# A change to a kernel

A Trainium2 kernel in Tile. Each change is traced through the code before it is run; then its result is given, and at the end why.

## The inputs

From the reference program:

~~~python
D_MODEL = 2048
BATCH = 1
SEQ = 512
DEPTH = 1
CHUNK = 64
N_MIXERS = 2
N_RWKV = (DEPTH + N_MIXERS - 1) // N_MIXERS
N_MAMBA = DEPTH // N_MIXERS
RWKV_HEAD = 64
RWKV_HEADS = D_MODEL // RWKV_HEAD
LORA_DECAY = 96
LORA_ICLR = 96
LORA_VALUE = 64
LORA_GATE = 256
GN_EPS = 64e-5
SSM_INNER = 2 * D_MODEL
SSM_HEAD = 64
SSM_HEADS = SSM_INNER // SSM_HEAD
SSM_GROUPS = 8
SSM_HPG = SSM_HEADS // SSM_GROUPS
SSM_STATE = 128
SSM_CONV = 4
SSM_BC = SSM_GROUPS * SSM_STATE
SSM_CONV_DIM = SSM_INNER + 2 * SSM_BC
SSM_PROJ = SSM_INNER + SSM_CONV_DIM + SSM_HEADS
FFN_HIDDEN = 5504
FFN_CONV = 3
RMS_EPS = 1e-6
N_MOD = 6
kernel_name = "rwkv7_mamba2_convffn_sandwich_adaln_trunk"
~~~

The reference program's inputs, by name, type and shape:

~~~text
x: float32 [1, 512, 2048]
c: float32 [1, 2048]
ada_w: float32 [2048, 12288]
ada_b: float32 [12288]
ada_table: float32 [1, 12288]
norm_mix_pre: float32 [1, 2048]
norm_mix_post: float32 [1, 2048]
norm_ffn_pre: float32 [1, 2048]
norm_ffn_post: float32 [1, 2048]
rwkv_mu: float32 [1, 6, 2048]
rwkv_w_rkv: float32 [1, 3, 2048, 2048]
rwkv_w0: float32 [1, 2048]
rwkv_w1: float32 [1, 2048, 96]
rwkv_w2: float32 [1, 96, 2048]
rwkv_a0: float32 [1, 2048]
rwkv_a1: float32 [1, 2048, 96]
rwkv_a2: float32 [1, 96, 2048]
rwkv_v0: float32 [0, 2048]
rwkv_v1: float32 [0, 2048, 64]
rwkv_v2: float32 [0, 64, 2048]
rwkv_g1: float32 [1, 2048, 256]
rwkv_g2: float32 [1, 256, 2048]
rwkv_k_k: float32 [1, 2048]
rwkv_k_a: float32 [1, 2048]
rwkv_r_k: float32 [1, 32, 64]
rwkv_ln_w: float32 [1, 2048]
rwkv_ln_b: float32 [1, 2048]
rwkv_w_o: float32 [1, 2048, 2048]
ssm_w_in: float32 [0, 2048, 10304]
ssm_conv_w: float32 [0, 4, 6144]
ssm_conv_b: float32 [0, 6144]
ssm_dt_bias: float32 [0, 64]
ssm_a_log: float32 [0, 64]
ssm_d: float32 [0, 64]
ssm_norm: float32 [0, 4096]
ssm_w_out: float32 [0, 4096, 2048]
ffn_w_in: float32 [1, 2048, 11008]
ffn_conv_w: float32 [1, 3, 11008]
ffn_conv_b: float32 [1, 11008]
ffn_w_out: float32 [1, 5504, 2048]
~~~

## The kernel

This version passes the check below. Parts that the changes do not touch are left out, as marked.

~~~python
from contextlib import ExitStack, nullcontext
import numpy as np
import concourse.bacc as bacc
import concourse.bass as bass
import concourse.tile as tile
from concourse import mybir
from concourse.bass_utils import run_bass_kernel_spmd
F32 = mybir.dt.float32
F32R = mybir.dt.float32r
AF = mybir.ActivationFunctionType
ALU = mybir.AluOpType
T = 512
P = 128
HD = 64
NC = T // HD
CH = 8
NL, NF = 4, 3
HS = (slice(0, T // 2), slice(T // 2, T))
ALL = slice(0, T)
KAPPA = float(np.exp(-0.5))
RMS_EPS = 1e-6
GN_EPS = 64e-5
VEC_D = ["b0", "b1", "b2", "b3", "b4", "b5", "t0", "t1", "t2", "t3", "t4", "t5", "npre", "npost", "fpre", "fpost",
         "mu0", "mu1", "mu2", "mu3", "mu4", "mu5", "w0", "a0", "kk", "ka", "rk", "lnw", "lnb", "c"]
VI = {n: i for i, n in enumerate(VEC_D)}
class Cfg:
    def __init__(self, D, F, LW, LA, LG):
        self.D, self.F, self.LW, self.LA, self.LG = D, F, LW, LA, LG
        self.KT = D // P
        self.FT = F // P
        self.GT = LG // P
        self.units = plan(self)
        self.nchunks = -(-len(self.units) // CH)
def out_passes(kt):
    sizes = []
    while kt:
        sizes.append(min(kt, 6 if kt > 4 else 4))
        kt -= sizes[-1]
    return sizes
def plan(g):
    KT, FT, GT = g.KT, g.FT, g.GT
    u = []
    nv0 = min(3, KT - 2) if KT > 2 else 0
    for kt in range(KT):
        u += [("w1", kt, 0), ("a1", kt, 0)] + [("g1", kt, j) for j in range(GT)]
        u += [("v", kt, b) for b in range(nv0)]
    for b in range(nv0, KT - 2):
        u += [("v", kt, b) for kt in range(KT)]
    u += [("v", kt, b) for kt in range(KT) for b in (KT - 2, KT - 1)]
    for b in range(KT - 2):
        u += [("k", kt, b) for kt in range(KT // 2)] + [("w2", 0, b), ("a2", 0, b)]
        u += [("k", kt, b) for kt in range(KT // 2, KT)]
    u += [(n, 0, KT - 2) for n in ("w2", "a2")]
    u += [("k", kt, b) for kt in range(KT) for b in (KT - 2, KT - 1)]
    u += [(n, 0, KT - 1) for n in ("w2", "a2")]
    for b in range(KT):
        u += [("r", kt, b) for kt in range(KT)]
        if b:
            u += [("g2", j, b - 1) for j in range(GT)]
    u += [("g2", j, KT - 1) for j in range(GT)]
    w0 = min(6, KT // 2)
    u += [("wo", kt, b) for b in (0, 1) for kt in range(w0)]
    u += [("wo", kt, b) for kt in range(w0, KT) for b in (0, 1)]
    for b in range(2, KT - NL):
        u += [("wo", kt, b) for kt in range(KT)]
    for _ in range(2):
        u += [("wo", kt, b) for b in range(KT - NL, KT) for kt in range(KT)]
    for _ in range(2):
        u += [("fi", kt, q * FT + j) for kt in range(KT) for j in range(NF) for q in (0, 1)]
    for j in range(NF, FT):
        u += [("fi", kt, q * FT + j) for q in (0, 1) for kt in range(KT)]
    b0 = 0
    for n in out_passes(KT):
        for _ in range(1 if b0 + n < KT else 2):
            u += [("fo", f, b) for f in range(FT) for b in range(b0, b0 + n)]
        b0 += n
    return u
def consts():
    i = np.arange(P)
    col = {}
    parts = []
    def add(name, a):
        col[name] = (sum(p.shape[1] for p in parts), a.shape[1])
        parts.append(a.astype(np.float32))
    h, m = i // HD, i % HD
    j = np.arange(HD)
    add("id64", (m[:, None] == j[None]).astype(np.float32))
    add("bo", (h[:, None] == h[None]).astype(np.float32))
    add("bo64", (h[:, None] == h[None]) / 64.0)
    add("cen", np.eye(P) - (h[:, None] == h[None]) / 64.0)
    strict = (j[None] < m[:, None]).astype(np.float32)
    add("m1", np.concatenate([strict, np.ones((P, HD)), strict], 1))
    incl = (m[:, None] <= j[None]).astype(np.float32)
    one = np.ones((P, HD), np.float32)
    hA = (h == 0)[:, None]
    add("m2", np.concatenate([np.where(hA, one, incl), np.where(hA, incl, one)], 1))
    add("mq0", np.concatenate([np.where(hA, one, incl), one], 1))
    add("mq1", np.concatenate([one, np.where(hA, incl, one)], 1))
    sc = np.ones((P, T), np.float32)
    sc[:, ::HD] = 0
    add("scan", sc)
    add("sel", (i % 32 == 0).astype(np.float32)[:, None])
    return np.concatenate(parts, 1), col
CONST, CCOL = consts()
def body(ctx, tc, g, ap):
    nc = tc.nc
    KT, FT, GT, D = g.KT, g.FT, g.GT, g.D
    V, S, G, PE = nc.vector, nc.scalar, nc.gpsimd, nc.tensor
    PSUM, DRAM = bass.MemoryType.PSUM, bass.MemoryType.DRAM
    cp = ctx.enter_context(tc.tile_pool(name="cp", bufs=1))
    wp = ctx.enter_context(tc.tile_pool(name="wp", bufs=1))
    pp = ctx.enter_context(tc.tile_pool(name="pp", bufs=1, space=PSUM))
    dp = ctx.enter_context(tc.tile_pool(name="dp", bufs=1, space=DRAM))
    def bank(i, shape=(P, T)):
        return pp.tile(list(shape), F32, tag=f"b{i}", name=f"bk{i}")
    def dram(name, shape):
        return dp.tile(list(shape), F32, tag=name, name=name)
    vec = cp.tile([P, len(VEC_D), KT], F32, name="vec")
    S.dma_start(vec, ap["vec"])
    fvec = cp.tile([P, 4, 2 * FT], F32, name="fvec")
    S.dma_start(fvec, ap["fvec"])
    ones = cp.tile([P, P], F32, name="ones")
    V.memset(ones, 1.0)
    def vc(name, kt):
        return vec[:, VI[name], kt:kt + 1]
    eps_r = cp.tile([P, 1], F32, name="eps_r")
    V.memset(eps_r, RMS_EPS)
    eps_g = cp.tile([P, 1], F32, name="eps_g")
    V.memset(eps_g, GN_EPS)
    bt = cp.tile([P, 6, KT], F32, name="bt")
    V.tensor_tensor(bt, vec[:, 0:6, :], vec[:, 6:12, :], ALU.add)
    oka = cp.tile([P, KT], F32, name="oka")
    V.tensor_scalar(oka, vec[:, VI["ka"], :], -1.0, 1.0, ALU.mult, ALU.add)
    csig = cp.tile([P, KT], F32, name="csig")
    S.activation(csig, vec[:, VI["c"], :], AF.Sigmoid)
    cs = cp.tile([P, KT], F32, name="cs")
    V.tensor_tensor(cs, csig, vec[:, VI["c"], :], ALU.mult)
    shm = cp.tile([P, KT], F32, name="shm")
    sm = cp.tile([P, KT], F32, name="sm")
    mods = {q: cp.tile([P, KT], F32, name=f"mod{q}") for q in (2, 3, 4, 5)}
    wst = {"load": 0, "split": 0, "use": 0, "raw": {}, "half": {}}
    def w_load():
        c = wst["load"]
        if c >= g.nchunks:
            return
        r = wp.tile([P, CH * P], F32, tag="wr", name="wr", bufs=3)
        nc.sync.dma_start(r, ap["w"][c])
        wst["raw"][c] = r
        wst["load"] = c + 1
    def w_split():
# ... lines 151 to 156 left out
        hi = wp.tile([P, n], F32R, tag="wh", name="wh", bufs=4)
        lo = wp.tile([P, n], F32R, tag="wl", name="wl", bufs=4)
# ... lines 159 to 162 left out
    def unit(*key):
        i = wst["use"]
        assert g.units[i] == key, (i, g.units[i], key)
        h = i // (CH // 2)
        while wst["load"] < min(g.nchunks, h // 2 + 3):
            w_load()
        while wst["split"] <= min(2 * g.nchunks - 1, h + 2):
            w_split()
        hi, lo = wst["half"][h]
        o = (i % (CH // 2)) * P
        wst["use"] = i + 1
        return hi[:, o:o + P], lo[:, o:o + P]
    sides, fast = [], []
    nt = [0]
    def tick():
        nt[0] += 1
        for s in list(sides):
            for _ in range(2 if s in fast and nt[0] % 2 else 1):
                if next(s, "end") == "end":
                    sides.remove(s)
                    break
    def drain(*gens):
        while any(s in sides for s in gens):
            tick()
    def mm3(out, key, x, start, stop, m=P, kp=P, cs=ALL):
        wh, wl = unit(*key)
        xh, xl = x
        PE.matmul(out[:, cs], wh[0:kp, 0:m], xh[0:kp, cs], start=start, stop=False)
        PE.matmul(out[:, cs], wh[0:kp, 0:m], xl[0:kp, cs], start=False, stop=False)
        PE.matmul(out[:, cs], wl[0:kp, 0:m], xh[0:kp, cs], start=False, stop=stop)
        tick()
    def split(pool, src, tag, bufs, parts=P, tagl=None):
        hi = pool.tile([P, T], F32R, tag=tag + "h", name=tag + "h", bufs=bufs)
        lo = pool.tile([P, T], F32R, tag=tag + "l", name=tag + "l", bufs=bufs)
        S.copy(hi[0:parts], src)
        V.tensor_tensor(lo[0:parts], src, hi[0:parts].bitcast(F32), ALU.subtract)
        return hi, lo
    def rstd(pool, acc, b, name):
        ps = bank(b)
        PE.matmul(ps, ones, acc, start=True, stop=True)
        return rstd_of(pool, ps, name)
    def rstd_of(pool, ps, name):
        r = pool.tile([P, T], F32, tag=name, name=name)
        S.activation(r, ps, AF.Ln, bias=eps_r, scale=1.0 / D)
        S.activation(r, r, AF.Exp, scale=-0.5)
        return r
    def exps(after, *acts):
        with tc.issue_after(after.ins):
            last = S.preload_act_table_set("natural_log_exp_and_others")
        for a in acts:
            with tc.issue_after(last.ins):
                last = S.activation(*a[0], **a[1])
        return last
    XB = KT + 1
    xp = ctx.enter_context(tc.tile_pool(name="xp", bufs=1))
    early = ExitStack()
    kp_ = early.enter_context(tc.tile_pool(name="kcp", bufs=1))
    cst = kp_.tile([P, CONST.shape[1]], F32, name="cst")
    S.dma_start(cst, ap["cst"])
    def K(name):
        o, n = CCOL[name]
        return cst[:, o:o + n]
    lp = early.enter_context(tc.tile_pool(name="lp", bufs=1))
# ... lines 226 to 231 left out
    d_y = [dram(f"d_y{i}", (P, T)) for i in range(KT)]
    d_x1 = [dram(f"d_x1{i}", (P, T)) for i in range(KT)]
    hp_stack = ExitStack()
    hp = hp_stack.enter_context(tc.tile_pool(name="hp", bufs=1))
    h_t = [hp.tile([P, T + 1], F32, tag=f"h{k}", name=f"h{k}") for k in range(KT)]
    s1 = ExitStack()
    sp = s1.enter_context(tc.tile_pool(name="sp", bufs=1))
    crep = sp.tile([P, KT, 32], F32, name="crep")
    V.tensor_copy(crep, cs.unsqueeze(2).to_broadcast([P, KT, 32]))
    ada_q = {}
    def ada_load(kt):
        if kt < KT:
            hs = []
            hk = -(-KT // 2)
            for q in range(0, KT, hk):
                t = sp.tile([P, hk, 2 * P], F32, tag="ada", name="ada", bufs=3)
                n = min(hk, KT - q)
                nc.sync.dma_start(t[:, 0:n], ap["ada1"][kt, :, q:q + n])
                hs += [t[:, i] for i in range(n)]
            ada_q[kt] = hs
    acc = sp.tile([P, T], F32, name="acc")
    for kt in range(KT):
# ... lines 254 to 256 left out
    for kt in range(KT):
# ... lines 258 to 260 left out
        else:
            sq = sp.tile([P, T], F32, tag="xn", name="sq", bufs=3)
# ... lines 263 to 265 left out
    def gemv(kt):
        if kt >= KT:
            return
        ps = bank(7)
        rows = ada_q.pop(kt)
        for q in range(KT):
            j = q % 4
            PE.matmul(ps[32 * j:32 * j + 32, 0:2 * P], crep[:, q], rows[q], start=q < 4, stop=q >= KT - 4)
        ev = sp.tile([P, 2 * P], F32, tag="ev", name="ev", bufs=2)
        n = min(4, KT) * 32
        S.copy(ev[0:n], ps[0:n, 0:2 * P])
        ada_q[("ev", kt)] = (ev, n)
    def gsel(kt):
        if kt >= KT:
            return
        ev, n = ada_q.pop(("ev", kt))
        ps = bank(7)
        for q in range(2):
            PE.matmul(ps[:, q:q + 1], ev[0:n, q * P:(q + 1) * P], K("sel")[0:n], start=True, stop=True)
        V.tensor_tensor(shm[:, kt:kt + 1], ps[:, 0:1], bt[:, 0, kt:kt + 1], ALU.add)
        V.tensor_tensor(sm[:, kt:kt + 1], ps[:, 1:2], bt[:, 1, kt:kt + 1], ALU.add)
        V.tensor_scalar(sm[:, kt:kt + 1], sm[:, kt:kt + 1], 1.0, vc("npre", kt), ALU.add, ALU.mult)
    def hslot():
        return (xp.tile([P, T], F32R, tag="xh", name="xh", bufs=XB), xp.tile([P, T], F32R, tag="xl", name="xl", bufs=XB))
    def split_to(hl, src):
        S.copy(hl[0], src)
        V.tensor_tensor(hl[1], src, hl[0].bitcast(F32), ALU.subtract)
        return hl
# ... lines 294 to 298 left out
    def pre(kt):
        if kt >= KT:
            return
        h = h_t[kt]
        xn = sp.tile([P, T], F32, tag="xn", name="xn", bufs=3)
        G.tensor_tensor(xn, h[:, 1:T + 1], rs1, ALU.mult)
        V.memset(h[:, 0:1], 0.0)
        S.activation(h[:, 1:T + 1], xn, AF.Identity, bias=shm[:, kt:kt + 1], scale=sm[:, kt:kt + 1])
        xxs[kt] = sp.tile([P, T], F32, tag="xx", name="xx", bufs=2)
        G.tensor_tensor(xxs[kt], h[:, 0:T], h[:, 1:T + 1], ALU.subtract)
# ... lines 309 to 313 left out
    for kt in range(KT):
# ... lines 315 to 317 left out
        def mixed(m):
            t = sp.tile([P, T], F32, tag="xm", name="xm", bufs=4)
            V.scalar_tensor_tensor(t, xx, vc(f"mu{m}", kt), h[:, 1:T + 1], ALU.mult, ALU.add)
            return t
# ... lines 322 to 334 left out
    for src, n, fn, dst in [(lbank[0], g.LW, AF.Tanh, d_th), (lbank[1], g.LA, AF.Copy, d_al)] + [
            (lbank[2 + j], P, AF.Sigmoid, d_sg[j]) for j in range(GT)]:
        t = sp.tile([P, T], F32, tag="xm", name="lr", bufs=4)
# ... lines 338 to 340 left out
    def ada_jobs(pool, vis, bk, pace, KS=2, bufs=2, eng=None, extra=0):
        eng = eng or V
        QC = min(512, D)
        nb = QC // P
        todo = [(vi, q, k0) for vi in vis for q in range(D // QC) for k0 in range(0, KT, KS)]
        got = {}
        done = []
        def fetch(i):
            if i < len(todo):
                vi, q, k0 = todo[i]
                got[i] = pool.tile([P, KS, QC], F32, tag="js", name="js", bufs=bufs)
                (G if eng is G else nc.sync).dma_start(got[i], ap["ada2"][vi - 2, q, :, k0:k0 + KS])
        def finish():
            vi, q, a = done.pop()
            ps = bank(bk)
            for b in range(nb):
                PE.matmul(ps[:, b:b + 1], a[:, b * P:(b + 1) * P], ones[:, 0:1], start=True, stop=True)
                yield
            V.tensor_tensor(mods[vi][:, q * nb:(q + 1) * nb], ps[:, 0:nb], bt[:, vi, q * nb:(q + 1) * nb], ALU.add)
        for i in range(bufs):
            fetch(i)
        yield
        t = 0
        for n, (vi, q, k0) in enumerate(todo):
            if k0 == 0:
                a = pool.tile([P, QC], F32, tag="ja", name="ja", bufs=1)
            w = got.pop(n)
            for i in range(KS):
                k = k0 + i
                if k == 0:
                    eng.tensor_scalar(a, w[:, i], cs[:, k:k + 1], None, ALU.mult)
                elif eng is G:
                    G.tensor_scalar(w[:, i], w[:, i], cs[:, k:k + 1], None, ALU.mult)
                    G.tensor_tensor(a, a, w[:, i], ALU.add)
                else:
                    eng.scalar_tensor_tensor(a, w[:, i], cs[:, k:k + 1], a, ALU.mult, ALU.add)
                if i == KS - 1:
                    fetch(n + bufs)
                if k0 >= KT // 2 and done:
                    yield from finish()
                t += 1
                yield
                if t % pace[0] < pace[1]:
                    yield
                for _ in range(extra):
                    yield
            if k0 + KS >= KT:
                done.append((vi, q, a))
        for _ in range(6):
            yield
        yield from finish()
    vp_stack = ExitStack()
    vp = vp_stack.enter_context(tc.tile_pool(name="vp", bufs=1))
    def v_out(ps, b):
        vs = vp.tile([P, T], F32, tag="vs", name="vs", bufs=2)
        S.copy(vs, ps)
        G.dma_start(d_v[b], vs)
        yield
        tp = bank(2 + b % 2)
        for q in range(T // P):
            PE.matmul(tp[:, q * P:(q + 1) * P], vs[:, q * P:(q + 1) * P], K("cen"), start=True, stop=True)
        vt = vp.tile([P, T // P, P], F32, tag="vt", name="vt", bufs=2)
        V.tensor_copy(vt, tp.rearrange("p (q c) -> p q c", c=P))
        G.dma_start(d_vt[b].rearrange("(q p) c -> p q c", p=P), vt)
        yield
    def x_rest():
        for kt in range(KT):
            h = h_t[kt]
            xx = vp.tile([P, T], F32, tag="xx", name="xx", bufs=2)
            V.tensor_tensor(xx, h[:, 0:T], h[:, 1:T + 1], ALU.subtract)
            for m, d in ((1, d_xk), (0, d_xr)):
                t = vp.tile([P, T], F32, tag=f"xm{m}", name="xm", bufs=2)
                V.scalar_tensor_tensor(t, xx, vc(f"mu{m}", kt), h[:, 1:T + 1], ALU.mult, ALU.add)
                G.dma_start(d[kt], t)
                yield
    xrest = x_rest()
    sides.append(xrest)
    jobs = ada_jobs(vp, (4,), 7, (4, 1), 1)
# ... lines 419 to 421 left out
    sides += vouts
    def kinner(name, b, x, ps, cs=ALL):
        for kt in range(KT):
            mm3(ps, (name, kt, b), x[kt], kt == 0, kt == KT - 1, cs=cs)
        return ps
    for b in range(nv0, KT - 2):
        ps = kinner("v", b, xv, bank(b % 2))
# ... lines 429 to 435 left out
    def next_x(dst, x, kt):
        t = lp.tile([P, T], F32, tag="rl", name="rl", bufs=3)
        nc.sync.dma_start(t, dst[kt])
        x[kt] = split_to(hslot(), t)
    def kouter(name, blocks, banks, x, after=None):
        ps = [bank(b) for b in banks]
        for kt in range(KT):
            for i, b in enumerate(blocks):
                mm3(ps[i], (name, kt, b), x[kt], kt == 0, kt == KT - 1)
            if after:
                after(kt)
        return ps
# ... lines 448 to 453 left out
        for _ in o:
# ... lines 455 to 458 left out
    lop = early.enter_context(tc.tile_pool(name="lop", bufs=1))
    ip = early.enter_context(tc.tile_pool(name="ip", bufs=1))
    sc = early.enter_context(tc.tile_pool(name="sc", bufs=1))
    ss_stack = ExitStack()
    pool_of = [ss_stack.enter_context(tc.tile_pool(name="scn1", bufs=1))]
    def c2(tag, bufs=1, shape=(P, NC, HD)):
        return pool_of[0].tile(list(shape), F32, tag=tag, name=tag, bufs=bufs)
    BND = [c2(f"bnd{i}", 1, (P, NC, 3, HD)) for i in range(2)]
    AB = c2("Ab", 1, (P, NC, P))
# ... lines 468 to 470 left out
    def lasting(tag, shape):
        return sc.tile(list(shape), F32, tag=tag, name=tag)
    TT, BH = lasting("tt", (P, NC, P)), lasting("bh", (P, NC, P))
    RI = lasting("ri", (P, 2, NC, HD))
    LH = [lasting(f"lh{i}", (P, NC, P)) for i in range(2)]
    RH = [lasting(f"rh{i}", (P, 2, NC, HD)) for i in range(2)]
    def fixed_parts():
        V.memset(TT, 0.0)
        yield
        V.memset(BH, 0.0)
        for i, hv in enumerate(HV):
            idb = K("id64")[hv].unsqueeze(1).to_broadcast([HD, NC, HD])
            yield
            V.tensor_copy(LH[i][hv, :, i * HD:i * HD + HD], idb)
            yield
            V.tensor_copy(RH[i][hv, 1 - i], idb)
            yield
            V.tensor_copy(RI[hv, 1 - i], idb)
    fixed = fixed_parts()
    lor = {}
    def lora_load(name, d, n):
        t = lp.tile([P, T], F32, tag="rl", name="rl", bufs=3)
        nc.sync.dma_start(t[0:n], d[0:n])
        lor[name] = split(lop, t[0:n], "lo" + name[-1], 1, n)
    lora_load("w0", d_th, g.LW)
    lora_load("w1", d_al, g.LA)
    d_bnd = [dram(f"d_bnd{i}", (P, NC, 3, HD)) for i in range(KT)]
# ... lines 498 to 500 left out
    BP = 4 if KT % 4 == 0 else 2
    NB = KT // BP
    BLK = BP * 32
    d_tn = [dram(f"d_tn{i}", (BP, 2, 2, NC, 32, 32)) for i in range(NB)]
    d_tt = [dram(f"d_tt{i}", (BP, 2, 2, NC, 32, 32)) for i in range(NB)]
    HV = (slice(0, HD), slice(HD, P))
    def flat(t):
        return t.rearrange("p c i -> p (c i)")
    prior = []
    def stage1(p, kps, zps):
        kf = kps
        sw = c2("sw")
# ... lines 513 to 517 left out
        sq = c2("sq")
# ... lines 519 to 525 left out
        E = c2("v", 2, (P, NC, HD + 1))
        V.memset(E[:, :, 0:1], 1.0)
        yield
        Ei = c2("Ei")
# ... lines 530 to 532 left out
        rs = c2("sq")
        V.tensor_scalar(flat(rs), ssp, 1e-24, None, ALU.max)
        yield
        with tc.issue_after(ei.ins):
            S.activation(rs, rs, AF.Ln)
            prior[:] = [S.activation(rs, rs, AF.Exp, scale=-0.5)]
        kp = c2("kp")
        V.tensor_tensor(flat(kp), flat(f), kf, ALU.mult)
        G.dma_start(d_kp[p], kp)
        G.dma_start(d_e[p], E[:, :, 1:HD + 1])
        bnd = BND[p % 2]
        yield
        kk = c2("kkn")
        V.scalar_tensor_tensor(flat(kk), kf, vc("kk", p), flat(rs), ALU.mult, ALU.mult)
        for i, hv in enumerate(HV):
            V.tensor_tensor(bnd[hv, :, 2 - 2 * i], kp[hv], Ei[hv], ALU.mult)
        yield
        for i, hv in enumerate(HV):
            V.scalar_tensor_tensor(AB[hv, :, HD - i * HD:P - i * HD], kk[hv], -1.0, E[hv, :, 0:HD], ALU.mult, ALU.mult)
        b = c2("cs")
        V.tensor_tensor(flat(b), flat(kk), flat(a), ALU.mult)
        for i, hv in enumerate(HV):
            V.tensor_tensor(bnd[hv, :, 2 * i], b[hv], Ei[hv], ALU.mult)
        G.dma_start(d_bnd[p], bnd)
# ... lines 557 to 566 left out
    def inverse(n):
        A = ip.tile([P, 32, 32], F32, tag="ia", name="ia")
        X = ip.tile([P, 32, 32], F32, tag="ix", name="ix")
        t = ip.tile([P, 32 * 8 + 16], F32, tag="it", name="it")
        for _ in range(8):
# ... lines 572 to 583 left out
        for _ in range(8):
# ... lines 585 to 596 left out
        yield
    def load_a(p):
        n, q = p // BP, p % BP
        rhs = c2("rhs", 1, (P, NC, P))
        ab = c2("sw", 1, (P, NC, 32))
        for i, hv in enumerate(HV):
            nc.sync.dma_start(rhs[hv], d_gs[p][hv, :, HD * i:HD * i + P])
            o = 2 * HD * (1 - i)
            nc.sync.dma_start(ab[i * HD + 32:i * HD + 64], d_gs[p][i * HD + 32:i * HD + 64, :, o:o + 32])
        tn = c2("tn", 1, (P, NC, 32))
        for h in range(2):
            nc.sync.dma_start(tn[h * HD:h * HD + 32], d_tn[n][q, h, 0].rearrange("c i j -> i c j"))
            for d in range(2):
                o = h * HD + d * 32
                nc.sync.dma_start(TT[o:o + 32, :, o:o + 32], d_tt[n][q, h, d].rearrange("c i j -> i c j"))
        return rhs, ab, tn
    def load_b(p):
        for i, hv in enumerate(HV):
            nc.sync.dma_start(BH[hv, :, HD - i * HD:P - i * HD], d_bnd[p][hv, :, 2 * i])
        E = c2("Ei")
        nc.sync.dma_start(E, d_e[p])
        kp = c2("kp")
        nc.sync.dma_start(kp, d_kp[p])
        return E, kp
    def load_v(p, h):
        t = svs[h] = c2(f"sv{h}", 1, (P, NC // 2, 2, HD))
        vt = d_vt[p][h * T // 2:(h + 1) * T // 2].rearrange("(c t) (h i) -> h t c i", t=HD, i=HD)
        nc.sync.dma_start(t[HD:P, :, 0], vt[0])
        nc.sync.dma_start(t[0:HD, :, 1], vt[1])
        if h == 0:
            V.memset(t[0:HD, 0, 0], 0.0)
            V.memset(t[HD:P, 0, 1], 0.0)
    def solve(p):
        rhs, ab, tn = ld_a.pop(p)
        up = bank(3, (P, NC, 32))
        us = c2("us", 1, (P, NC, 32))
        for c in range(NC):
            for h in range(2):
                lo = slice(h * HD + 32, h * HD + 64)
                PE.matmul(up[h * HD:h * HD + 32, c], ab[lo, c], TT[lo, c, lo], start=True, stop=True)
        S.copy(us[0:32], up[0:32])
        S.copy(us[64:96], up[64:96])
        yield
        yield
        wz = bank(3, (P, NC, 32))
        for c in range(NC):
            for h in range(2):
                hi = slice(h * HD, h * HD + 32)
                PE.matmul(wz[hi, c], tn[hi, c], us[hi, c], start=True, stop=True)
        V.tensor_copy(TT[0:32, :, 32:64], wz[0:32])
        V.tensor_copy(TT[64:96, :, 96:128], wz[64:96])
        yield
        yield
        for c0 in (0, 4):
            hb = bank(4 if c0 else 3, (P, 4, P))
            for c in range(c0, c0 + 4):
                PE.matmul(hb[:, c - c0], TT[:, c], rhs[:, c], start=True, stop=True)
            cp_ = V.tensor_copy if c0 else S.copy
            cp_(LH[0][HV[1], c0:c0 + 4], hb[HV[1]])
            cp_(LH[1][HV[0], c0:c0 + 4], hb[HV[0]])
            yield
            yield
        if p + 1 < KT:
            ld_a[p + 1] = load_a(p + 1)
    def transfer():
        for p in range(KT):
            while not queue:
                yield
            while p >= 2 and p - 2 not in bonused:
                yield
            rsb = queue.pop(0)
            E, kp = ld_b.pop(p)
            v = c2("v")
            nc.sync.dma_start(v, d_v[p])
            el = c2("el", 2, (P, NC))
            V.tensor_copy(el, E[:, :, HD - 1])
            for i, hv in enumerate(HV):
                V.tensor_tensor(RI[hv, i], rsb[hv], E[hv], ALU.mult)
                S.copy(RH[i][hv, i], RI[hv, i])
            yield
            rkr = c2("sq")
            V.scalar_tensor_tensor(flat(rkr), flat(rsb), vc("rk", p), flat(kp), ALU.mult, ALU.mult)
            taken.add(p)
            yield
            for c0 in (0, 4):
                gb = bank(5 if c0 else 3, (P, 4, 2, HD))
                for c in range(c0, c0 + 4):
                    PE.matmul(gb[:, c - c0], BH[:, c], RI[:, :, c], start=True, stop=True)
                for i in range(2):
                    o = HV[1 - i]
                    V.tensor_tensor(RH[i][o, :, c0:c0 + 4].rearrange("p q c i -> p c q i"), gb[o],
                                    K("m2")[o].rearrange("p (q i) -> p q i", i=HD).unsqueeze(1).to_broadcast([HD, 4, 2, HD]), ALU.mult)
                yield
                yield
            grammed.add(p)
            bb = bank(2)
            PE.matmul(bb, K("bo"), flat(rkr), start=True, stop=True)
            bv = c2("bv", 2)
            V.tensor_tensor(flat(bv), bb, flat(v), ALU.mult)
            yield
            qzs = [None, None]
            for h in range(2):
                while at[0] < 8 * (p - 1) + 4 + 4 * h:
                    yield
                qzs[h] = [c2(f"qz{i}{h}", 1, (P, 2, NC // 2, HD)) for i in range(2)]
                for i in range(2):
                    qb = bank(4 + i, (P, 4, 2, HD))
                    for c in range(4):
                        PE.matmul(qb[:, c], LH[i][:, 4 * h + c], RH[i][:, :, 4 * h + c], start=True, stop=True)
                    V.tensor_tensor(qzs[h][i].rearrange("p q c i -> p c q i"), qb,
                                    K(f"mq{i}").rearrange("p (q i) -> p q i", i=HD).unsqueeze(1).to_broadcast([P, 4, 2, HD]), ALU.mult)
                    yield
                ready[(p, h)] = (qzs[h], el, bv)
            if p + 1 < KT:
                for i, hv in enumerate(HV):
                    nc.sync.dma_start(LH[i][hv, :, HD - i * HD:P - i * HD], d_bnd[p + 1][hv, :, 2 - 2 * i])
                ld_b[p + 1] = load_b(p + 1)
                yield from solve(p + 1)
    def chain():
        for p in range(KT):
            yp = bank((7, 1)[p % 2])
            for c in range(NC):
                while (p, c // 4) not in ready:
                    yield
                qz, el, bv = ready[(p, c // 4)]
                sv, q = svs[c // 4][:, c % 4], c % 4
                if c < NC - 1:
                    sb = bank(6, (P, HD))
                    for i, hv in enumerate(HV):
                        PE.matmul(sb[hv], qz[i][:, 1 - i, q], sv[:, i], start=True, stop=True)
                    sn = svs[(c + 1) // 4][:, (c + 1) % 4]
                    for i, hv in enumerate(HV):
                        if c % 2:
                            V.tensor_scalar(sn[hv, i], sb[hv], el[hv, c:c + 1], None, ALU.mult)
                        else:
                            S.activation(sn[hv, i], sb[hv], AF.Copy, scale=el[hv, c:c + 1])
                for i, hv in enumerate(HV):
                    PE.matmul(yp[hv, c * HD:(c + 1) * HD], sv[:, i], qz[i][:, i, q], start=True, stop=True)
                at[0] += 1
                if c % 4 == 3 and p + 1 < KT:
                    load_v(p + 1, c // 4)
                yield
                yield
            tail = norm(p, yp, bv)
            next(tail)
            sides.append(tail)
    def norm(p, yp, bv):
        sqy = c2("sqy")
        sqi = S.activation(flat(sqy), yp, AF.Square)
        yield
        vb = bank(2)
        PE.matmul(vb, K("bo64"), flat(sqy), start=True, stop=True)
        rs = c2("sqy")
        exps(sqi, ((flat(rs), vb, AF.Ln), dict(bias=eps_g)), ((rs, rs, AF.Exp), dict(scale=-0.5)))
        yield
        cen = rs
        V.scalar_tensor_tensor(flat(cen), yp, vc("lnw", p), flat(rs), ALU.mult, ALU.mult)
        V.scalar_tensor_tensor(flat(cen), flat(bv), vc("lnb", p), flat(cen), ALU.add, ALU.add)
        bonused.add(p)
        while p not in zgs:
            yield
        y = c2("y")
# ... lines 759 to 761 left out
    def lora2(p):
        zw, za = bank(2), bank(3)
        mm3(zw, ("w2", 0, p), lor["w0"], True, True, kp=g.LW)
        mm3(za, ("a2", 0, p), lor["w1"], True, True, kp=g.LA)
        return zw, za
    sides.append(fixed)
    inv = [inverse(n) for n in range(NB)]
    begun = set()
    def invert_ready(done):
        for n in range(NB):
            if n not in begun and done >= (n + 1) * BP:
                begun.add(n)
                sides.append(inv[n])
    s1_of = None
    kb = (0, 1, 7)
    for b in range(KT - 2):
        ps = bank(kb[b % 3])
        for kt in range(KT):
# ... lines 780 to 796 left out
    def last_two():
        yield from s1_of
        yield from stage1(KT - 1, pk[1], z)
    s1_last = last_two()
# ... lines 801 to 805 left out
    yx = [None] * KT
    def gate(p):
        while len(normed) < p - 1:
            tick()
        zg = bank(2)
        for j in range(GT):
            mm3(zg, ("g2", j, p), lor["g" + str(j)], j == 0, j == GT - 1)
        zgs[p] = c2("zg", 2)
        S.copy(flat(zgs[p]), zg)
    ld_a, ld_b = {}, {}
    queue, normed, bonused, taken, grammed = [], set(), set(), set(), set()
    svs, at, ready = [None, None], [0], {}
    s2_a, s2_b = transfer(), chain()
    for b in range(KT):
        ps = bank(0 if b else kb[KT % 3])
        for kt in range(KT):
            mm3(ps, ("r", kt, b), xr[kt], kt == 0, kt == KT - 1)
            if b == KT - 1 and kt < KT - 3:
                next_x(d_y, yx, kt)
        if b:
            gate(b - 1)
        else:
            drain(s1_last)
            invert_ready(KT)
            drain(fixed)
            ss_stack.close()
            pool_of[0] = ss_stack.enter_context(tc.tile_pool(name="scn2", bufs=1))
            jp = pool_of[0]
            drain(inv[0])
            ld_a[0], ld_b[0] = load_a(0), load_b(0)
            for i, hv in enumerate(HV):
                nc.sync.dma_start(LH[i][hv, :, HD - i * HD:P - i * HD], d_bnd[0][hv, :, 2 - 2 * i])
            for _ in solve(0):
                pass
            load_v(0, 0)
            load_v(0, 1)
            sides.extend((s2_a, s2_b))
            jobs = ada_jobs(jp, (2,), 2, (1, 1), 1, 2, G, 2)
            sides.append(jobs)
        drain(inv[min(b + 1, KT - 1) // BP])
        while len(taken) < b - 1:
            tick()
        rsb = sc.tile([P, NC, HD], F32, tag="rsb", name="rsb", bufs=2)
        S.copy(flat(rsb), ps)
        queue.append(rsb)
    gate(KT - 1)
    po = [bank(0), None]
    w0 = min(6, KT // 2)
    for kt in range(w0):
        if yx[kt] is None:
            next_x(d_y, yx, kt)
        mm3(po[0], ("wo", kt, 0), yx[kt], kt == 0, False)
    while len(grammed) < KT:
        tick()
    po[1] = bank(3)
    for kt in range(w0):
        mm3(po[1], ("wo", kt, 1), yx[kt], kt == 0, False)
    for kt in range(w0, KT):
        if kt + 2 < KT and yx[kt + 2] is None and kt + 3 < KT:
            next_x(d_y, yx, kt + 2)
        if kt == KT - 2:
            next_x(d_y, yx, kt)
        if kt == KT - 1:
            drain(s2_a, s2_b)
            while len(normed) < KT:
                tick()
            next_x(d_y, yx, kt)
        for i in range(2):
            mm3(po[i], ("wo", kt, i), yx[kt], kt == 0, kt == KT - 1)
    drain(jobs)
    ss_stack.close()
    early.close()
    ap_ = ctx.enter_context(tc.tile_pool(name="actp", bufs=1))
    def spare(i, name):
        return ap_.tile([P, T], F32, tag=f"act{FT - 1 - i}", name=name)
    gm, sf, gf = (cp.tile([P, KT], F32, name=n) for n in ("gm", "sf", "gf"))
# ... lines 882 to 885 left out
    xts, sqs, hts, hus = ([spare(KT + o + i, n) for i in range(m)] for o, m, n in (
        (4, 6, "xt"), (10, 2, "osq"), (12, 2, "ht"), (14, 2, "hu")))
    def block_out(b, ps, acc, dst, sq, cs=ALL):
        S.copy(dst[:, cs], ps[:, cs])
        if b == 0:
            S.activation(acc[:, cs], ps[:, cs], AF.Square)
        else:
            S.activation(sq[:, cs], ps[:, cs], AF.Square)
            V.tensor_tensor(acc[:, cs], acc[:, cs], sq[:, cs], ALU.add)
    def rstd_to(r, acc, b, cs):
        ps = bank(b)
        PE.matmul(ps[:, cs], ones, acc[:, cs], start=True, stop=True)
        S.activation(r[:, cs], ps[:, cs], AF.Ln, bias=eps_r, scale=1.0 / D)
        S.activation(r[:, cs], r[:, cs], AF.Exp, scale=-0.5)
# ... lines 900 to 902 left out
        cs = HS[h]
        for kt in range(min(4, KT)):
# ... lines 905 to 907 left out
        for kt in range(KT):
# ... lines 909 to 923 left out
        for kt in range(KT):
# ... lines 925 to 937 left out
                G.dma_start(d_x1[kt], yo[kt])
                yield
    for b in range(KT - NL):
        ps = po[b] if b < 2 else kinner("wo", b, yx, bank(2 + b % 2))
        yo[b] = spare(b, "yo")
        block_out(b, ps, acc1, yo[b], sqs[b % 2])
        if b == 1:
            jobs = ada_jobs(ap_, (3,), 7, (1, 1), 1, 3)
            sides.append(jobs)
    for b in range(KT - NL, KT):
        yo[b] = spare(b, "yo")
    halves = [between(0), between(1)]
# ... lines 950 to 962 left out
    def conv(ps, c, tag):
        u = ap_.tile([P, T], F32, tag=tag, name=tag, bufs=2)
        S.activation(u, ps, AF.Identity, bias=fvec[:, 3, c:c + 1], scale=fvec[:, 2, c:c + 1])
        V.scalar_tensor_tensor(u[:, 1:T], ps[:, 0:T - 1], fvec[:, 1, c:c + 1], u[:, 1:T], ALU.mult, ALU.add)
        V.scalar_tensor_tensor(u[:, 2:T], ps[:, 0:T - 2], fvec[:, 0, c:c + 1], u[:, 2:T], ALU.mult, ALU.add)
        return u
    def hidden(j, pg, pv):
        ug = conv(pg, j, "ug")
        S.activation(ug, ug, AF.Silu)
        uv = conv(pv, FT + j, "uv")
        act[j] = ap_.tile([P, T], F32, tag=f"act{j}", name="act")
        V.tensor_tensor(act[j], ug, uv, ALU.mult)
    order = (2, 3, 6, 4, 5, 0, 1)
    pf = [bank(order[i]) for i in range(2 * NF)]
    for h in range(2):
        for kt in range(KT):
# ... lines 979 to 984 left out
    jobs = ada_jobs(ap_, (5,), 7, (8, 7), 1, 3)
# ... lines 986 to 997 left out
    acc2 = ap_.tile([P, T], F32, name="acc2")
    rs4 = ap_.tile([P, T], F32, name="rs4")
    fo = [None] * KT
    def last(h, b):
        cs = HS[h]
        rstd_to(rs4, acc2, b, cs)
        yield
        for kt in range(KT):
            if h:
                xt = ap_.tile([P, T], F32, tag=f"act{kt % FT}", name="x1t")
            else:
                xt = ap_.tile([P, T], F32, tag="uv", name="x1t", bufs=2)
            nc.sync.dma_start(xt[:, cs], d_x1[kt][:, cs])
            e = G if h and kt % 4 == 3 else V
            if e is V:
                V.scalar_tensor_tensor(fo[kt][:, cs], fo[kt][:, cs], gf[:, kt:kt + 1], rs4[:, cs], ALU.mult, ALU.mult)
            else:
                S.activation(fo[kt][:, cs], fo[kt][:, cs], AF.Copy, scale=gf[:, kt:kt + 1])
                G.tensor_tensor(fo[kt][:, cs], fo[kt][:, cs], rs4[:, cs], ALU.mult)
            e.tensor_tensor(xt[:, cs], fo[kt][:, cs], xt[:, cs], ALU.add)
            nc.sync.dma_start(ap["out"][kt, :, cs], xt[:, cs])
            yield
    b0 = 0
    nb = 0
    for n in out_passes(KT):
        end = b0 + n == KT
        for h in range(2 if end else 1):
            cs = HS[h] if end else ALL
            pf = [bank((nb + i) % 8) for i in range(n)]
            nb += n
            ahl = {}
            for f in range(FT):
                for e in range(f, min(f + 3, FT)):
                    if e not in ahl:
                        ahl[e] = hslot()
                        S.copy(ahl[e][0][:, cs], act[e][:, cs])
                        V.tensor_tensor(ahl[e][1][:, cs], act[e][:, cs], ahl[e][0][:, cs].bitcast(F32), ALU.subtract)
                for i in range(n):
                    mm3(pf[i], ("fo", f, b0 + i), ahl[f], f == 0, f == FT - 1, cs=cs)
                del ahl[f]
            for i in range(n):
                b = b0 + i
                if h == 0:
                    fo[b] = xp.tile([P, T], F32, tag="xh" if b % 2 else "xl", name="fo", bufs=XB)
                sq = ap_.tile([P, T], F32, tag="ug", name="osq", bufs=2)
                block_out(b, pf[i], acc2, fo[b], sq, cs)
            if end:
                tail = last(h, (nb + 4) % 8)
                if h:
                    for _ in tail:
                        pass
                else:
                    sides.append(tail)
        b0 += n
    while sides:
        tick()
WMAP = [("w1", "rwkv_w1"), ("a1", "rwkv_a1"), ("g1", "rwkv_g1"), ("w2", "rwkv_w2"), ("a2", "rwkv_a2"), ("g2", "rwkv_g2"),
        ("wo", "rwkv_w_o"), ("fi", "ffn_w_in"), ("fo", "ffn_w_out")]
def layout(x):
    D, F = x["x"].shape[-1], x["ffn_w_out"].shape[1]
    g = Cfg(D, F, x["rwkv_w1"].shape[2], x["rwkv_a1"].shape[2], x["rwkv_g1"].shape[2])
    KT, FT = g.KT, g.FT
# ... lines 1060 to 1082 left out
def kernel(**inputs):
    g, arrays = layout({n: np.asarray(v) for n, v in inputs.items()})
    nc = bacc.Bacc("TRN2", target_bir_lowering=False, num_devices=1)
    ap = {n: nc.dram_tensor(n, v.shape, mybir.dt.from_np(v.dtype), kind="ExternalInput").ap() for n, v in arrays.items()}
    ap["out"] = nc.dram_tensor("out", (g.KT, P, T), F32, kind="ExternalOutput").ap()
    with tile.TileContext(nc, schedule_with_timeline_sim=True) as tc:
        with ExitStack() as ctx:
            body(ctx, tc, g, ap)
    r = run_bass_kernel_spmd(nc, [arrays], core_ids=[0])
    out = r.results[0]["out"]
    return np.ascontiguousarray(out.reshape(g.D, T).T)[None]
~~~

## The check

Each version is built for the chip and then run in the instruction-level simulator with its race detector on. The run must end, and the outputs must be finite and agree with the reference within bounds. A version can fail by a data race, a semaphore race, a deadlock, NaN or inf, wrong values, a read of memory that it has not written, or a refusal by the build. The simulator fills memory that was never written with NaN and refuses most reads of bytes that still belong to an earlier tile. Tile gives a tile its slot at its first write; tiles of one tag take their slots in the order in which the code first writes them, while other ready work may be reordered; a deadlock over slots is found when the kernel is built.

## Change 1, to the kernel above

~~~diff
--- before.py
+++ after.py
@@ -15,6 +15,8 @@
 NC = T // HD
 CH = 8
 NL, NF = 4, 3
+W0, N2 = 3, 1
+NE = 3
 HS = (slice(0, T // 2), slice(T // 2, T))
 ALL = slice(0, T)
 KAPPA = float(np.exp(-0.5))
@@ -37,6 +39,11 @@
         sizes.append(min(kt, 6 if kt > 4 else 4))
         kt -= sizes[-1]
     return sizes
+def first_out(kt):
+    return max(1, kt - W0), 2 + N2
+def out_order(ft, n):
+    e = ft - min(ft, NE)
+    return [(f, i) for f in range(e) for i in range(n)] + [(f, i) for i in range(n) for f in range(e, ft)]
 def plan(g):
     KT, FT, GT = g.KT, g.FT, g.GT
     u = []
@@ -57,11 +64,11 @@
         u += [("r", kt, b) for kt in range(KT)]
         if b:
             u += [("g2", j, b - 1) for j in range(GT)]
-    u += [("g2", j, KT - 1) for j in range(GT)]
-    w0 = min(6, KT // 2)
-    u += [("wo", kt, b) for b in (0, 1) for kt in range(w0)]
-    u += [("wo", kt, b) for kt in range(w0, KT) for b in (0, 1)]
-    for b in range(2, KT - NL):
+    w0, n0 = first_out(KT)
+    u += [("wo", kt, 0) for kt in range(w0)] + [("g2", j, KT - 1) for j in range(GT)]
+    u += [("wo", kt, b) for b in range(1, n0) for kt in range(w0)]
+    u += [("wo", kt, b) for kt in range(w0, KT) for b in range(n0)]
+    for b in range(n0, KT - NL):
         u += [("wo", kt, b) for kt in range(KT)]
     for _ in range(2):
         u += [("wo", kt, b) for b in range(KT - NL, KT) for kt in range(KT)]
@@ -72,7 +79,7 @@
     b0 = 0
     for n in out_passes(KT):
         for _ in range(1 if b0 + n < KT else 2):
-            u += [("fo", f, b) for f in range(FT) for b in range(b0, b0 + n)]
+            u += [("fo", f, b0 + i) for f, i in out_order(FT, n)]
         b0 += n
     return u
 def consts():
@@ -86,7 +93,6 @@
     j = np.arange(HD)
     add("id64", (m[:, None] == j[None]).astype(np.float32))
     add("bo", (h[:, None] == h[None]).astype(np.float32))
-    add("bo64", (h[:, None] == h[None]) / 64.0)
     add("cen", np.eye(P) - (h[:, None] == h[None]) / 64.0)
     strict = (j[None] < m[:, None]).astype(np.float32)
     add("m1", np.concatenate([strict, np.ones((P, HD)), strict], 1))
@@ -370,7 +376,7 @@
                 if k == 0:
                     eng.tensor_scalar(a, w[:, i], cs[:, k:k + 1], None, ALU.mult)
                 elif eng is G:
-                    G.tensor_scalar(w[:, i], w[:, i], cs[:, k:k + 1], None, ALU.mult)
+                    G.tensor_tensor(w[:, i], w[:, i], cs[:, k:k + 1].to_broadcast([P, QC]), ALU.mult)
                     G.tensor_tensor(a, a, w[:, i], ALU.add)
                 else:
                     eng.scalar_tensor_tensor(a, w[:, i], cs[:, k:k + 1], a, ALU.mult, ALU.add)
@@ -542,7 +548,7 @@
         G.dma_start(d_e[p], E[:, :, 1:HD + 1])
         bnd = BND[p % 2]
         yield
-        kk = c2("kkn")
+        kk = rs
         V.scalar_tensor_tensor(flat(kk), kf, vc("kk", p), flat(rs), ALU.mult, ALU.mult)
         for i, hv in enumerate(HV):
             V.tensor_tensor(bnd[hv, :, 2 - 2 * i], kp[hv], Ei[hv], ALU.mult)
@@ -597,13 +603,11 @@
         yield
     def load_a(p):
         n, q = p // BP, p % BP
-        rhs = c2("rhs", 1, (P, NC, P))
-        ab = c2("sw", 1, (P, NC, 32))
+        rhs, ab, tn = (sc.tile([P, NC, n], F32, tag=t, name=t) for t, n in (("rhs", P), ("ab", 32), ("tn", 32)))
         for i, hv in enumerate(HV):
             nc.sync.dma_start(rhs[hv], d_gs[p][hv, :, HD * i:HD * i + P])
             o = 2 * HD * (1 - i)
             nc.sync.dma_start(ab[i * HD + 32:i * HD + 64], d_gs[p][i * HD + 32:i * HD + 64, :, o:o + 32])
-        tn = c2("tn", 1, (P, NC, 32))
         for h in range(2):
             nc.sync.dma_start(tn[h * HD:h * HD + 32], d_tn[n][q, h, 0].rearrange("c i j -> i c j"))
             for d in range(2):
@@ -613,11 +617,13 @@
     def load_b(p):
         for i, hv in enumerate(HV):
             nc.sync.dma_start(BH[hv, :, HD - i * HD:P - i * HD], d_bnd[p][hv, :, 2 * i])
-        E = c2("Ei")
+        E = sc.tile([P, NC, HD], F32, tag="E", name="E")
         nc.sync.dma_start(E, d_e[p])
+        return E
+    def load_k(p):
         kp = c2("kp")
         nc.sync.dma_start(kp, d_kp[p])
-        return E, kp
+        return kp
     def load_v(p, h):
         t = svs[h] = c2(f"sv{h}", 1, (P, NC // 2, 2, HD))
         vt = d_vt[p][h * T // 2:(h + 1) * T // 2].rearrange("(c t) (h i) -> h t c i", t=HD, i=HD)
@@ -629,7 +635,7 @@
     def solve(p):
         rhs, ab, tn = ld_a.pop(p)
         up = bank(3, (P, NC, 32))
-        us = c2("us", 1, (P, NC, 32))
+        us = ab
         for c in range(NC):
             for h in range(2):
                 lo = slice(h * HD + 32, h * HD + 64)
@@ -665,7 +671,7 @@
             while p >= 2 and p - 2 not in bonused:
                 yield
             rsb = queue.pop(0)
-            E, kp = ld_b.pop(p)
+            E, kp = ld_b.pop(p), ld_k.pop(p)
             v = c2("v")
             nc.sync.dma_start(v, d_v[p])
             el = c2("el", 2, (P, NC))
@@ -710,11 +716,11 @@
             if p + 1 < KT:
                 for i, hv in enumerate(HV):
                     nc.sync.dma_start(LH[i][hv, :, HD - i * HD:P - i * HD], d_bnd[p + 1][hv, :, 2 - 2 * i])
-                ld_b[p + 1] = load_b(p + 1)
+                ld_b[p + 1], ld_k[p + 1] = load_b(p + 1), load_k(p + 1)
                 yield from solve(p + 1)
     def chain():
         for p in range(KT):
-            yp = bank((7, 1)[p % 2])
+            yp = bank((1, 7)[p % 2])
             for c in range(NC):
                 while (p, c // 4) not in ready:
                     yield
@@ -745,9 +751,9 @@
         sqi = S.activation(flat(sqy), yp, AF.Square)
         yield
         vb = bank(2)
-        PE.matmul(vb, K("bo64"), flat(sqy), start=True, stop=True)
+        PE.matmul(vb, K("bo"), flat(sqy), start=True, stop=True)
         rs = c2("sqy")
-        exps(sqi, ((flat(rs), vb, AF.Ln), dict(bias=eps_g)), ((rs, rs, AF.Exp), dict(scale=-0.5)))
+        exps(sqi, ((flat(rs), vb, AF.Ln), dict(bias=eps_g, scale=1.0 / HD)), ((rs, rs, AF.Exp), dict(scale=-0.5)))
         yield
         cen = rs
         V.scalar_tensor_tensor(flat(cen), yp, vc("lnw", p), flat(rs), ALU.mult, ALU.mult)
@@ -812,67 +818,71 @@
             mm3(zg, ("g2", j, p), lor["g" + str(j)], j == 0, j == GT - 1)
         zgs[p] = c2("zg", 2)
         S.copy(flat(zgs[p]), zg)
-    ld_a, ld_b = {}, {}
+    ld_a, ld_b, ld_k = {}, {}, {}
     queue, normed, bonused, taken, grammed = [], set(), set(), set(), set()
     svs, at, ready = [None, None], [0], {}
     s2_a, s2_b = transfer(), chain()
+    opened, jobs = [], []
+    def begin():
+        while fixed in sides or inv[0] in sides:
+            yield
+        ld_a[0], ld_b[0] = load_a(0), load_b(0)
+        for i, hv in enumerate(HV):
+            nc.sync.dma_start(LH[i][hv, :, HD - i * HD:P - i * HD], d_bnd[0][hv, :, 2 - 2 * i])
+        while s1_last in sides:
+            yield
+        invert_ready(KT)
+        ss_stack.close()
+        pool_of[0] = ss_stack.enter_context(tc.tile_pool(name="scn2", bufs=1))
+        opened.append(True)
+        ld_k[0] = load_k(0)
+        yield from solve(0)
+        load_v(0, 0)
+        load_v(0, 1)
+        jobs.append(ada_jobs(pool_of[0], (2,), 2, (1, 1), 1, 2, G, 2))
+        sides.extend((s2_a, s2_b, jobs[0]))
+    sides.append(begin())
     for b in range(KT):
-        ps = bank(0 if b else kb[KT % 3])
+        ps = bank((kb[KT % 3], kb[(KT - 2) % 3])[b] if b < 2 else 0)
         for kt in range(KT):
             mm3(ps, ("r", kt, b), xr[kt], kt == 0, kt == KT - 1)
-            if b == KT - 1 and kt < KT - 3:
+            if b == KT - 1 and kt in normed:
                 next_x(d_y, yx, kt)
         if b:
+            while not opened:
+                tick()
             gate(b - 1)
-        else:
-            drain(s1_last)
-            invert_ready(KT)
-            drain(fixed)
-            ss_stack.close()
-            pool_of[0] = ss_stack.enter_context(tc.tile_pool(name="scn2", bufs=1))
-            jp = pool_of[0]
-            drain(inv[0])
-            ld_a[0], ld_b[0] = load_a(0), load_b(0)
-            for i, hv in enumerate(HV):
-                nc.sync.dma_start(LH[i][hv, :, HD - i * HD:P - i * HD], d_bnd[0][hv, :, 2 - 2 * i])
-            for _ in solve(0):
-                pass
-            load_v(0, 0)
-            load_v(0, 1)
-            sides.extend((s2_a, s2_b))
-            jobs = ada_jobs(jp, (2,), 2, (1, 1), 1, 2, G, 2)
-            sides.append(jobs)
         drain(inv[min(b + 1, KT - 1) // BP])
         while len(taken) < b - 1:
             tick()
         rsb = sc.tile([P, NC, HD], F32, tag="rsb", name="rsb", bufs=2)
         S.copy(flat(rsb), ps)
         queue.append(rsb)
-    gate(KT - 1)
-    po = [bank(0), None]
-    w0 = min(6, KT // 2)
-    for kt in range(w0):
-        if yx[kt] is None:
-            next_x(d_y, yx, kt)
-        mm3(po[0], ("wo", kt, 0), yx[kt], kt == 0, False)
-    while len(grammed) < KT:
-        tick()
-    po[1] = bank(3)
-    for kt in range(w0):
-        mm3(po[1], ("wo", kt, 1), yx[kt], kt == 0, False)
+    w0, n0 = first_out(KT)
+    po = [None] * n0
+    for b in range(n0):
+        if b == 1:
+            while len(grammed) < KT:
+                tick()
+            gate(KT - 1)
+        if b == 2:
+            while (KT - 1, 1) not in ready:
+                tick()
+        po[b] = bank((0, 3, 5, 4)[b])
+        for kt in range(w0):
+            if yx[kt] is None:
+                while kt not in normed:
+                    tick()
+                next_x(d_y, yx, kt)
+            mm3(po[b], ("wo", kt, b), yx[kt], kt == 0, False)
     for kt in range(w0, KT):
-        if kt + 2 < KT and yx[kt + 2] is None and kt + 3 < KT:
-            next_x(d_y, yx, kt + 2)
-        if kt == KT - 2:
-            next_x(d_y, yx, kt)
-        if kt == KT - 1:
-            drain(s2_a, s2_b)
-            while len(normed) < KT:
-                tick()
-            next_x(d_y, yx, kt)
-        for i in range(2):
-            mm3(po[i], ("wo", kt, i), yx[kt], kt == 0, kt == KT - 1)
-    drain(jobs)
+        while kt not in normed:
+            tick()
+        next_x(d_y, yx, kt)
+        for b in range(n0):
+            mm3(po[b], ("wo", kt, b), yx[kt], False, kt == KT - 1)
+    drain(s2_a, s2_b)
+    drain(jobs[0])
     ss_stack.close()
     early.close()
     ap_ = ctx.enter_context(tc.tile_pool(name="actp", bufs=1))
@@ -938,7 +948,7 @@
                 G.dma_start(d_x1[kt], yo[kt])
                 yield
     for b in range(KT - NL):
-        ps = po[b] if b < 2 else kinner("wo", b, yx, bank(2 + b % 2))
+        ps = po[b] if b < n0 else kinner("wo", b, yx, bank((2, 6)[b % 2]))
         yo[b] = spare(b, "yo")
         block_out(b, ps, acc1, yo[b], sqs[b % 2])
         if b == 1:
@@ -1026,21 +1036,19 @@
             pf = [bank((nb + i) % 8) for i in range(n)]
             nb += n
             ahl = {}
-            for f in range(FT):
+            for f, i in out_order(FT, n):
                 for e in range(f, min(f + 3, FT)):
                     if e not in ahl:
                         ahl[e] = hslot()
                         S.copy(ahl[e][0][:, cs], act[e][:, cs])
                         V.tensor_tensor(ahl[e][1][:, cs], act[e][:, cs], ahl[e][0][:, cs].bitcast(F32), ALU.subtract)
-                for i in range(n):
-                    mm3(pf[i], ("fo", f, b0 + i), ahl[f], f == 0, f == FT - 1, cs=cs)
-                del ahl[f]
-            for i in range(n):
-                b = b0 + i
-                if h == 0:
-                    fo[b] = xp.tile([P, T], F32, tag="xh" if b % 2 else "xl", name="fo", bufs=XB)
-                sq = ap_.tile([P, T], F32, tag="ug", name="osq", bufs=2)
-                block_out(b, pf[i], acc2, fo[b], sq, cs)
+                mm3(pf[i], ("fo", f, b0 + i), ahl[f], f == 0, f == FT - 1, cs=cs)
+                if f == FT - 1:
+                    b = b0 + i
+                    if h == 0:
+                        fo[b] = xp.tile([P, T], F32, tag="xh" if b % 2 else "xl", name="fo", bufs=XB)
+                    sq = ap_.tile([P, T], F32, tag="ug", name="osq", bufs=2)
+                    block_out(b, pf[i], acc2, fo[b], sq, cs)
             if end:
                 tail = last(h, (nb + 4) % 8)
                 if h:
~~~

### Trace

**1. Hunks in order.**
- Constants: `W0, N2 = 3, 1`, `NE = 3`.
- `first_out`, `out_order`: for KT=16, w0=13 and n0=3.
- `plan`: order of "wo", the last "g2", and "fo".
- `consts`: "bo64" removed, 512 bytes per partition.
- `ada_jobs`: the GpSimd multiply becomes `tensor_tensor` with a broadcast of `cs`.
- `stage1`: `kk = rs`, so tag kkn goes and the slot of tag sq is held longer.
- `load_a`: rhs, ab and tn move to pool sc.
- `load_b`: E moves to sc; new `load_k` keeps kp in c2.
- `solve`: `us = ab`.
- `chain`: yp banks become (1, 7).
- `norm`: "bo" with scale 1/HD.
- Main r loop: generator `begin`, banks 1, 7, then 0, `kt in normed`.
- Output projection: banks 0, 3, 5, waits on normed.
- kinner banks (2, 6).
- "fo" loop by `out_order`, with no `del ahl[f]`.

**2. Weight stream, "wo".** `unit` asserts the order. The plan gives wo(0..12, 0), then g2(0..1, 15), then wo for b=1 and b=2 over kt 0..12, then kt 13..15 with b 0..2. The code runs b=0 over 13 kt. At `if b == 1` it ticks and then calls `gate(KT - 1)`, which takes the two g2 units, before b=1's first mm3. The last loop is kt outer, b inner. Ticks reach only generators, and none of those printed calls `mm3`. Blocks 3..11 follow with `range(n0, KT - NL)`; the code tests `b < n0`. The orders agree.

**3. Accumulation flags.** The first loop passes start `kt == 0`, stop False. The second passes start False, stop `kt == KT - 1`. Each po has its own bank, so no other group's start flag clears its written bits, which the PSUM page of the Trainium skill says would lose a partial sum.

**4. "fo" order.** FT=43 gives e=40. Both plan and code call `out_order`, for n = 6, 6, 4, 4. First trip: f=0, i=0 makes ahl[0..2]. f=39 makes ahl[41]; f=40 at i=0 makes ahl[42]; i=1 goes back to f=40, still in the dictionary. Does keeping the Python entries hold 17 slots for ever? Release follows a tile's accessors, and `yx` likewise keeps its references while later code reuses xh and xl. ahl[17] waits only for reads of older tiles. fo takes at most 8 slots of each tag, leaving 9 for three live tiles and prefetch. `f == FT - 1` occurs once per i, after its full sum, and `acc2` still begins with b=0.

**5. Ends of the fo passes.** nb goes 6, 12, 16, 20. The h=0 tail uses bank 4 while h=1 uses banks 0..3; the last tail uses bank 0 after its group is read. The h=0 tail touches columns 0..255 and the h=1 blocks columns 256..511 of fo and acc2.

**6. Group norm.** Before: sum/64 through the matrix, then Ln(x + eps). Now "bo" gives the sum and `scale=1.0 / HD` is applied before the bias: ScalarE computes func(scale*in + bias), as the ScalarE page says. The values are equal. No printed use of "bo64" is left; parts of stage1 are left out.

**7. GpSimd operand.** w[:, i] is [128, 512] and `cs[:, k:k+1].to_broadcast([P, QC])` is the same shape with step 0. Both are in SBUF and fp32, and no PSUM operand is involved. `cs` is written at the start. Nothing printed forbids a repeated source element.

**8. `kk = rs`.** The write is elementwise over its own input, all contiguous. Nothing printed reads rs later as the norm. Tag sq is next requested in the following stage1, after the printed reads of kk. Lines 557 to 566 are left out; at worst a request there waits for those reads.

**9. `us = ab`.** The DMA writes partitions 32:64 and 96:128 of ab. The first matmuls read `ab[lo]`, exactly those. `S.copy(us[0:32], ...)` and `us[64:96]` write the other halves, and `us[hi, c]` reads 0:32 and 64:96. Every byte read is written and no two uses overlap. The generator expression's `n` does not disturb the outer n used by `d_tn[n]`.

**10. `begin`.** It waits for fixed and inv[0], then loads A and B of block 0 into sc while stage1(15) may still use scn1. TT and BH were zeroed by fixed, so the DMAs land after. Is inv[0] certain to have started? Its start is in left-out lines; `invert_ready` starts it once four blocks are done. scn1 closes only after s1_last leaves sides. load_k, zg and load_v come later; `gate(0)` waits for `opened`. s2_a and s2_b enter after solve(0) and both load_v.

**11. Can a while loop at build time spin?** b=0 needs inv[0] and taken ≥ -1. b=1 needs opened. b=2 needs taken ≥ 1: transfer(0) has rsb0 in queue. rsb2's slot needs rsb0's reads, already issued. inv[3] starts in `begin`, during b=1 at latest, and load_a(12) comes only after transfer(10). At the end kt ≤ 12 in normed needs gates up to 12, done. grammed(15) needs bonused(13), which is set before the zgs wait. gate(15) needs 14 norms, 0..13. (15,1) in ready needs at ≥ 120, within chain(14). normed(15) needs zgs[15], set at b == 1. No cycle.

**12. PSUM banks.** r(0) is in bank 1 and copied before chain(0) can get its operands; r(1) is in bank 7, copied before queue holds rsb1, so before yp(1) takes bank 7. r(2) takes bank 0 after opened. po[1]=bank 3 comes after grammed(15), the last gb; solve has no block 16. po[2]=bank 5 comes after the last qb. Banks 2, 6, 1 and 7 stay for norm and chain. kinner's bank 6 follows the drained chain.

**13. yx.** At b=15 `kt in normed` could hold for 13, since gate(13) ran at b=14. The later `next_x(d_y, yx, 13)` then loads it again; the first copy is unread and its slot returns. Block 14 cannot be normed before gate(14). 17 slots cover 16 yx. Every d_y read follows normed; the line adding to it is left out.

**14. Names.** `jobs` becomes a list filled by begin, `drain(jobs[0])` reads it, and only afterwards is it rebound. ld_k is filled for 0 and for p+1 before each pop.

**15. Space.** sc gains 4096+1024+1024+2048 = 8192 bytes. During scn1, kkn (2048) and bo64 (512) go: net +5632. In scn2, rhs, the sw-tagged ab, tn, Ei and us go, 9216 bytes, so that phase shrinks. The scn1 total includes left-out tags and cannot be formed. From the printed parts, about 39 KB remains for scn1, of which about 31 KB is named. This stays an open risk.

**16. Weighing.** No order, value or slot fault was found. The riskiest new access is the early load of block 0 and the pool change inside `begin`, closed by `while s1_last in sides` and `while not opened`. The remaining doubt is scn1 space and the left-out stage1 lines. The forecast is that the version passes.

Verdict before the run: it passes the check (chance of passing: 77 in 100).

### Result

The version passed the check.

## Why change 1 passed

A near version produced NaN or inf:

~~~text
NonfiniteError: d_y12_181 has 65536 nan elements, 100%
~~~

From that version to this one (the hunks that bear on the fault; 15 others are left out):

~~~diff
--- before.py
+++ after.py
@@ -822,17 +825,16 @@
     opened, jobs = [], []
     def begin():
+        while fixed in sides or inv[0] in sides:
+            yield
+        ld_a[0], ld_b[0] = load_a(0), load_b(0)
+        for i, hv in enumerate(HV):
+            nc.sync.dma_start(LH[i][hv, :, HD - i * HD:P - i * HD], d_bnd[0][hv, :, 2 - 2 * i])
         while s1_last in sides:
             yield
         invert_ready(KT)
-        while fixed in sides or inv[0] in sides:
-            yield
         ss_stack.close()
         pool_of[0] = ss_stack.enter_context(tc.tile_pool(name="scn2", bufs=1))
         opened.append(True)
-        ld_a[0], ld_b[0] = load_a(0), load_b(0)
-        for i, hv in enumerate(HV):
-            nc.sync.dma_start(LH[i][hv, :, HD - i * HD:P - i * HD], d_bnd[0][hv, :, 2 - 2 * i])
-        for _ in range(BW):
-            yield
+        ld_k[0] = load_k(0)
         yield from solve(0)
         load_v(0, 0)
@@ -840,13 +842,12 @@
         jobs.append(ada_jobs(pool_of[0], (2,), 2, (1, 1), 1, 2, G, 2))
         sides.extend((s2_a, s2_b, jobs[0]))
+    sides.append(begin())
     for b in range(KT):
         ps = bank((kb[KT % 3], kb[(KT - 2) % 3])[b] if b < 2 else 0)
         for kt in range(KT):
             mm3(ps, ("r", kt, b), xr[kt], kt == 0, kt == KT - 1)
-            if b == KT - 1 and kt < KT - 3:
+            if b == KT - 1 and kt in normed:
                 next_x(d_y, yx, kt)
-        if b == 0:
-            sides.append(begin())
-        else:
+        if b:
             while not opened:
                 tick()
~~~

The place most easily broken is the early prefetch of `d_y` in the last r block. With KT = 16, `gate(13)` runs at b = 14 and waits only for `len(normed)` of 12, which covers blocks 0 to 11.

The near version then read `d_y[kt]` for every kt in `kt < KT - 3`, so its last read was `d_y[12]`, a block nothing had waited for. Its message names d_y12 with 65536 NaN elements, which is 128 × 512: the whole tile was read before its writer had been issued. The wait `while kt not in normed` in the output loop could not help, because `yx[12]` was already filled.

Here the prefetch is guarded by `if b == KT - 1 and kt in normed`, and a skipped tile is loaded later behind `while kt not in normed`. This rule comes from the code and the message: a read traced before its write gets no dependence on that write.

The original kernel had the same unguarded line. There `for _ in solve(0): pass` and `sides.extend((s2_a, s2_b))` ran after the drains that follow r block 0 and before any matmul of r block 1. That head start is likely what kept block 12 ahead, since no wait did. The near version appended `begin()` only after r block 0 and spent ticks in it, including `BW` of them, so the chain lagged.

On a chip. No chip run of this version is shown, and a pass in the simulator leaves that open.

The trace in hindsight. The forecast was right. Step 13 decided it, though tersely: "Every d_y read follows normed". Step 16 ranked another access as riskiest, the early load and pool change in `begin`, while the near version failed at the `d_y` prefetch.

Recounts agree: fo banks and nb of 6, 12, 16, 20; 120 chain steps; 8192 bytes gained in sc and a net 5632 during scn1.

Step 15's 31 KB of named tags does add up (30784). Steps 8 and 10 leaned on left-out lines. The pass settles the space, the stage1 lines and the start of inv[0] for the build and simulator.

To carry over. When a change delays a generator that writes DRAM tiles, check each prefetch of those tiles for a wait or test on that same tile's index. A fixed bound such as `kt < KT - 3` holds only while the producer happens to be far enough ahead.
